# A change to a kernel

A Trainium2 kernel in raw Bass. Each change is traced through the code before it is run; then its result is given, and at the end why.

## The inputs

From the reference program:

~~~python
D_MODEL = 1024
BATCH = 1
SEQ = 1024
DEPTH = 1
DEC_BATCH = 1
DEC_SEQ = 512
PAST_LEN = 128
RWKV_HEAD = 64
RWKV_WIDTH = D_MODEL // 2
RWKV_HEADS = RWKV_WIDTH // RWKV_HEAD
DECAY_LORA = 64
ICLR_LORA = 64
GATE_LORA = 128
GN_EPS = 64e-5
MLA_HEADS = 8
QK_NOPE = 64
QK_ROPE = 32
V_HEAD = 64
Q_LORA = 768
KV_LORA = 256
ROPE_THETA = 10000.0
Q_BLOCK = 128
N_GROUPS = 4
EXPERTS_PER_GROUP = 8
N_EXPERTS = N_GROUPS * EXPERTS_PER_GROUP
TOP_K = 2
D_EXPERT = 256
MOE_BLOCK = 128
N_BRANCHES = 2
EPS = 1e-6
RWKV_COLS = 3 * RWKV_WIDTH + 2 * DECAY_LORA + 2 * ICLR_LORA + GATE_LORA
MLA_COLS = Q_LORA + KV_LORA + QK_ROPE
GATE_COLS = N_BRANCHES * D_MODEL
IN_COLS = RWKV_COLS + MLA_COLS + GATE_COLS
RWKV_SPLITS = (RWKV_WIDTH, 2 * RWKV_WIDTH, 3 * RWKV_WIDTH,
               3 * RWKV_WIDTH + DECAY_LORA, 3 * RWKV_WIDTH + 2 * DECAY_LORA,
               3 * RWKV_WIDTH + 2 * DECAY_LORA + ICLR_LORA,
               3 * RWKV_WIDTH + 2 * DECAY_LORA + 2 * ICLR_LORA)
~~~

The reference program's inputs, by name, type and shape:

~~~text
x_prompt: float32 [1, 1024, 1024]
x_sample: float32 [1, 512, 1024]
c_prompt: float32 [1, 1024]
c_sample: float32 [1, 1024]
w_ada: float32 [1, 1024, 6144]
b_ada: float32 [1, 6144]
norm1: float32 [1, 1024]
w_in: float32 [1, 1024, 5024]
shift_mu: float32 [1, 2, 1920]
decay_w0: float32 [1, 2, 512]
decay_up: float32 [1, 2, 64, 512]
iclr_a0: float32 [1, 2, 512]
iclr_up: float32 [1, 2, 64, 512]
gate_up: float32 [1, 128, 512]
k_k: float32 [1, 512]
k_a: float32 [1, 512]
r_k: float32 [1, 8, 64]
gn_w: float32 [1, 512]
gn_b: float32 [1, 512]
w_o_rwkv: float32 [1, 512, 1024]
q_a_norm: float32 [1, 768]
w_uq: float32 [1, 768, 768]
kv_a_norm: float32 [1, 256]
w_uk: float32 [1, 256, 512]
w_uv: float32 [1, 256, 512]
q_nope_norm: float32 [1, 64]
q_rope_norm: float32 [1, 32]
k_nope_norm: float32 [1, 64]
k_rope_norm: float32 [1, 32]
w_o_mla: float32 [1, 512, 1024]
b_merge: float32 [1, 2048]
w_out: float32 [1, 1024, 1024]
norm2: float32 [1, 1024]
w_rg: float32 [1, 1024, 4]
b_rg: float32 [1, 4]
w_re: float32 [1, 1024, 32]
b_re: float32 [1, 32]
w13: float32 [1, 32, 1024, 512]
w2: float32 [1, 32, 256, 1024]
~~~

## The kernel

This version passes the check below. Parts that the changes do not touch are left out, as marked.

~~~python
from contextlib import ExitStack
import numpy as np
import concourse.bass as bass
from concourse import mybir
ALU = mybir.AluOpType
ACT = mybir.ActivationFunctionType
AX = mybir.AxisListType
F32 = mybir.dt.float32
I32 = mybir.dt.int32
U32 = mybir.dt.uint32
F32R = mybir.dt.float32r
P = 128
D = 1024
DF = D // P
SEQS = (1024, 512)
TOK = sum(SEQS)
TT = TOK // P
NB = 512
NT = TOK // NB
# ... lines 20 to 28 left out
SHIFT1, SCALE1, GATE1, SHIFT2, SCALE2, GATE2 = range(6)
N_SHIFTED = 24
N_GATES = 16
class Chain:
    def __init__(self, eng, sem, base=0, i=None, per=0):
        self.eng, self.sem, self.base, self.i, self.per, self.n = eng, sem, base, i, per, 0
    def value(self):
        v = self.base + self.n
        return v if self.i is None else self.i * self.per + v
    def __call__(self, ins):
        self.n += 1
        ins.then_inc(self.sem, 1)
        self.eng.wait_ge(self.sem, self.value())
    def end(self):
        assert self.i is None or self.n == self.per, (self.n, self.per)
# ... lines 44 to 53 left out
    def sb(self, name, shape, dt=F32):
        return self.ctx.enter_context(self.nc.sbuf_tensor(name, shape, dt))
    def ps(self, name, shape, dt=F32):
        return self.ctx.enter_context(self.nc.psum_tensor(name, shape, dt))
    def sem(self, name):
        self.sems.append(self.nc.alloc_semaphore(name))
        return self.sems[-1]
def col(consts, name, k=0, n=None):
# ... lines 62 to 67 left out
def keep_busy(nc, consts, out, n):
    for _ in range(n):
        nc.tensor.matmul(out, consts["ident"][:], consts["p_end"][:].rearrange("p d f n -> p (d f n)"), start=True, stop=True)
# ... lines 71 to 92 left out
        pick = s.sb("mod_pick", [P, 2])
# ... lines 94 to 297 left out
def project_in_and_operands(nc, dram, consts, h_hi, h_lo):
# ... lines 299 to 301 left out
    with ExitStack() as ctx:
        s = Scope(nc, ctx)
        PAIRS = (N_SHIFTED + N_GATES) // 2
# ... lines 305 to 309 left out
        row = s.sb("p_row", [P, 2, TOK + 3])
# ... lines 311 to 322 left out
        WIDE = [P, RF, P]
# ... lines 324 to 326 left out
        e_in = [s.sb("e_in0", WIDE), th_w[1]]
        p_ex, p_inv = e_ex, e_in
        outs = s.sb("wkv_out", [P, 2, 2, RF, 4, CH])
        ps = s.ps("ps_in", [P, 2, NT, NB])
# ... lines 331 to 334 left out
        w_split = [s.sem(f"w_in_split{b}") for b in range(2)]
        w_loaded = [s.sem(f"w_in_loaded{b}") for b in range(2)]
        full = [[s.sem(f"in_full{b}{n}") for n in range(NT)] for b in range(2)]
        copied = [s.sem(f"in_copied{b}") for b in range(2)]
        mixed, mix_stored, ready, own = (s.sem("in_" + n) for n in ("mixed", "stored", "ready", "own"))
# ... lines 340 to 582 left out
        def _(dve):
# ... lines 584 to 608 left out
            def exponents(t, d):
                dve.wait_ge(m["thw_ready"], 2 * t + (d + 1))
                step(nc.vector.tensor_scalar(th_w[d][:], th_w[d][:], -0.5 * DECAY, -0.5 * DECAY, ALU.mult, ALU.add))
                flat = lambda x: x[:].rearrange("p f t -> p (f t)")
# ... lines 613 to 659 left out
HEADS = 8
BLK = 32
LEVELS = 5
def wkv_scan(nc, dram, consts):
    with ExitStack() as ctx:
# ... lines 665 to 672 left out
        blk = s.sb("block_selectors", [P, 4])
# ... lines 674 to 691 left out
        Q = s.ps("ps_wkv_q", [P, 2, 2, RF * CH])
        W = s.ps("ps_wkv_w", [P, H, CH])
        S = s.ps("ps_wkv_s", [P, 2, RF * CH])
        LV = s.ps("ps_wkv_levels", [P, 2, 2 * H, BLK])
        G = s.ps("ps_wkv_g", [P, 2, 512])
# ... lines 697 to 719 left out
        def decay(i, k, d, f):
            n, to = where(i + k, d), 1 - chunk(k, d)
# ... lines 722 to 1081 left out
        def _(dve):
# ... lines 1083 to 1090 left out
            def turned(dst, src):
                flat = lambda a: a.rearrange("p h t -> p (h t)")
# ... lines 1093 to 1180 left out
NOPE, ROPE = 64, 32
# ... lines 1182 to 1189 left out
def mla_project(nc, dram, consts):
    with ExitStack() as ctx:
# ... lines 1192 to 1298 left out
                mm = nc.tensor.matmul(ps_st[:, at:at + 1], lat_sum[:, t % 2, b], consts["ones"][:, 0:1], start=True, stop=True)
# ... lines 1300 to 1435 left out
        def _(pool):
            def rope_heads(t):
# ... lines 1438 to 1452 left out
                wide = [P, HEADS, ROPE]
# ... lines 1454 to 1568 left out
def attention(nc, dram, consts, om_t):
    with ExitStack() as ctx:
# ... lines 1571 to 1591 left out
        PAIRS = HEADS // 2
        K0, K1 = SEQS[0] // P, SEQS[1] // P
        rows = [(0, t, K0) for t in range(0, K0, QT)] + [(SEQS[0], K0 + t, K1) for t in range(0, K1, QT)]
        groups = [(pair,) + row for pair in range(PAIRS) for row in rows]
        of_group = lambda nk: [((j,), h) for j in range(QT) for h in range(2)] if nk == K0 else [(tuple(range(QT)), h) for h in range(2)]
        units = [(g,) + unit for g, group in enumerate(groups) for unit in of_group(group[3])]
        N, G = len(units), len(groups)
# ... lines 1599 to 1608 left out
        K, Q = 0, 1
        parts = [(0, h, kind, at) for h in range(2) for kind, at in ((K, half_0), (Q, half_0), (K, half_1))]
        split_at, needed = {}, {}
        for pair in range(PAIRS):
            own = [(1, 0, Q, half_1), (3, 1, Q, half_1), (5, 0, K, last), (7, 0, Q, last), (9, 1, K, last), (11, 1, Q, last)]
# ... lines 1614 to 1642 left out
        def _(pe):
            def scores(n):
# ... lines 1645 to 1650 left out
                for c in range(2):
                    row = P * (t + js[c % len(js)])
# ... lines 1653 to 1671 left out
            def values(g, i):
# ... lines 1673 to 1745 left out
        def _(dve):
# ... lines 1747 to 1768 left out
            def inverse(n):
# ... lines 1770 to 1778 left out
                    ins = nc.vector.tensor_scalar(inv_wide[:, g % 2, 2 * j + h], consts["ones"][:, 0:64], inv[:, n % 2, c:c + 1], None, ALU.mult)
# ... lines 1780 to 1799 left out
EXPERTS, GROUPS, PER_GROUP = 32, 4, 8
ROUTER = GROUPS + EXPERTS
def finish_and_merge(nc, dram, consts, om_t, merged):
    with ExitStack() as ctx:
# ... lines 1804 to 1807 left out
        GB, RB, PITCH = 4, 3, 4
# ... lines 1809 to 1814 left out
        gate = s.sb("branch_gate", [P, GB, NB])
# ... lines 1816 to 1821 left out
        ps = s.ps("ps_branch", [P, 2, NB])
# ... lines 1823 to 1828 left out
        g_in = [s.sem(f"fm_gate_in{b}") for b in range(GB)]
# ... lines 1830 to 1993 left out
        def _(dve):
# ... lines 1995 to 2060 left out
            for u in range(len(units)):
# ... lines 2062 to 2082 left out
                if u == half + 4:
# ... lines 2084 to 2092 stand in the diff
        w2 = consts["w2_tile"]
        w_now = w2[:].rearrange("p b k d -> p (b k) d")
        w_r = s.sb("w_router", [P, DF, ROUTER])
        b_r = s.sb("b_router", [P, ROUTER])
# ... lines 2097 to 2099 left out
        h2 = s.sb("h2_tile", [P, 2, D])
# ... lines 2101 to 2111 stand in the diff
        x1_stored = [s.sem(f"x1_stored{n}") for n in range(NT)]
# ... lines 2113 to 2157 left out
        def _(pool):
            pool.dma_start(norm2, dram["norm2"][:].partition_broadcast(P)).then_inc(m["norm_in"], 16)
            pool.wait_ge(consts["mod_stored"], 16 * TT)
            for q in range(2):
                for j, part in enumerate((GATE1, SHIFT2, SCALE2)):
                    row = (part * 2 + q) * DF
# ... lines 2164 to 2168 left out
        def _(pe):
            def part(t, n, k):
# ... lines 2171 to 2186 left out
            def turn(t):
# ... lines 2188 to 2192 left out
                mm.then_inc(m["t_full"], 1)
            def route(t):
                pe.wait_ge(m["t_copied"], t + 1)
                if t > 0:
                    pe.wait_ge(m["r_done"], t)
# ... lines 2198 to 2203 stand in the diff
            for t in range(2, TT):
                pe.wait_ge(m["staged"], t + 1)
                pe.wait_ge(m["x1_ready"], t - 1)
# ... lines 2207 to 2218 stand in the diff
                if t >= 2:
                    act.wait_ge(m["full"], t - 1)
                nc.scalar.copy(stage_hi[:, t % 2], tile(t)).then_inc(m["hi_ready"], 1)
            def copy_turned(t):
                act.wait_ge(m["t_full"], t + 1)
# ... lines 2224 to 2233 left out
            for t in range(TT):
# ... lines 2235 to 2244 left out
                nc.scalar.activation(st[:, b, 2:3], st[:, b, 1:2], ACT.Sqrt).then_inc(m["sqrt"], 1)
# ... lines 2246 to 2249 left out
        def _(dve):
# ... lines 2251 to 2259 stand in the diff
                dve.wait_ge(m["w_hi_ready"], k + 1)
                nc.vector.tensor_tensor(w_lo[:, k], w_now[:, k % 4], w_hi[:, k].bitcast(F32), ALU.subtract).then_inc(m["w_split"], 1)
            dve.wait_ge(m["norm_in"], 16)
            for q in range(2):
# ... lines 2264 to 2279 stand in the diff
                nc.vector.reciprocal(st[:, b, 2:3], st[:, b, 2:3]).then_inc(m["inverse"], 1)
                dve.wait_ge(m["inverse"], t + 1)
                if t == 0:
                    dve.wait_ge(m["gain2"], 2)
                nc.vector.scalar_tensor_tensor(out=by_chunk(h2[:, b]), in0=tile(t), scalar=st[:, b, 2:3], in1=by_chunk(rows[:, q, 2]),
                                               op0=ALU.mult, op1=ALU.mult).then_inc(m["h2_scaled"], 1)
                dve.wait_ge(m["h2_scaled"], t + 1)
# ... lines 2287 to 2298 stand in the diff
STATIC = OWN + 2
FAR = 1e30
TABLES = {}
_n = 0
for _name, _w in (("rank_groups", GROUPS), ("rank_experts", EXPERTS), ("full_at", TT - 1), ("expert_no", EXPERTS), ("over_no", OVER),
                  ("pick", TOP * TT), ("row_no", MB), ("block_no", BLOCKS), ("before", P)):
    TABLES[_name] = (_n, _w)
    _n += _w
NTABLES = _n
def route_and_experts(nc, dram, consts, merged, logits, weight):
    with ExitStack() as ctx:
        s = Scope(nc, ctx)
        G, E, T, F2, HK = GROUPS, EXPERTS, TT, D_EXPERT // P, DF // 2
        KT = TOP * T
        def table(name):
            first, width = TABLES[name]
            return consts["tables"][:, first:first + width]
        SLOTS = NT + 1
        raw = s.sb("w13_now", [P, DF, 2 * D_EXPERT])
        gates = s.sb("gate2_broadcast", [P, 2, D])
        row_gate = s.sb("row_gate", [P, 2, D])
        gate_part = consts["latents_then_v"]
        row_w = s.sb("row_weights", [P, BLOCKS, 2])
        row_w_now = s.sb("row_weights_now", [P, 2, 2])
        no_row = s.sb("no_row", [P, 1])
        w2 = consts["w2_tile"]
        xb = s.sb("xb", [P, 2, D])
        xt_hi, xt_lo = s.sb("xb_high", [P, 2, DF, P], F32R), s.sb("xb_low", [P, 2, DF, P], F32R)
        th = s.sb("gate_tanh", [P, D_EXPERT])
# ... lines 2328 to 2334 stand in the diff
        ps_h = [s.ps(f"ps_hidden{b}", [P, 2 * D_EXPERT]) for b in range(2)]
        ps_ht = s.ps("ps_hidden_t", [P, F2, P])
        ps_ids = s.ps("ps_ids", [P, 512])
        early = ExitStack()
        e = Scope(nc, early)
        first = e.sb("w13_first", [P, DF, 2 * D_EXPERT])
# ... lines 2341 to 2361 stand in the diff
        x_in, from_ready, to_ready, stored, weights_ready = (pair(n) for n in ("x_in", "from_ready", "to_ready", "stored", "weights_ready"))
# ... lines 2363 to 2384 left out
        def _(sp):
# ... lines 2386 to 2425 left out
                    load_w2(ts[b], b, e[b])
# ... lines 2427 to 2438 stand in the diff
                                        bounds_check=TOK - 1, oob_is_err=False).then_inc(x_in[b], 16)
# ... lines 2440 to 2451 left out
            for t in range(STATIC + 4):
# ... lines 2453 to 2459 stand in the diff
                    store(t - 4)
            def body(i, ts):
                for b in range(2):
                    pool.wait_ge(x_in[b], (OWN // 2) * 16 + 16 * i)
                    alone(pool, m["unread"])
                    nc.gpsimd.tensor_copy(from_now[:, b:b + 1], row_from[:, bass.ds(2 * i + (OWN + b), 1)]).then_inc(from_ready[b], 1)
# ... lines 2466 to 2475 left out
                for b in range(2):
                    pool.wait_ge(stored[0], (OWN // 2) * 16 + 16 * i + 16 * b)
                    alone(pool, m["unread"])
                    pool.wait_ge(stored[1], (OWN // 2) * 16 + 16 * i)
                    alone(pool, m["unread"])
                    nc.gpsimd.tensor_copy(to_now[:, b:b + 1], row_to[:, bass.ds(2 * i + (OWN + b), 1)]).then_inc(to_ready[b], 1)
# ... lines 2482 to 2484 left out
                    scatter(b, to_now[:, b:b + 1])
# ... lines 2486 to 2505 stand in the diff
                if not isinstance(t, int) or t >= 2:
                    pe.wait_ge(m["x_hi"], t - 1)
                    pe.wait_ge(m["x_lo"], t - 1)
# ... lines 2509 to 2512 left out
                for k in range(DF):
                    mm = nc.tensor.transpose(ps_xy[b][:, k // 4, P * (k % 4):P * (k % 4) + P], xb[:, b, P * k:P * k + P], consts["ident"][:])
                mm.then_inc(m["turned"], 1)
# ... lines 2516 to 2522 stand in the diff
                    if plain:
# ... lines 2524 to 2540 left out
            def out_of_hidden(t, b, x_turned):
# ... lines 2542 to 2544 left out
                pe.wait_ge(m["x_lo"], t + x_turned)
# ... lines 2546 to 2550 left out
            for t in range(STATIC):
# ... lines 2552 to 2557 stand in the diff
                turn_hidden(t)
            out_of_hidden(STATIC - 1, 1, 1)
# ... lines 2560 to 2566 left out
                    out_of_hidden(ts[b], b, 1)
# ... lines 2568 to 2576 stand in the diff
                if not isinstance(t, int) or t >= 2:
# ... lines 2578 to 2592 left out
            def gate(t, b):
                act.wait_ge(m["h_full"], t + 1)
                if not isinstance(t, int) or t >= 1:
                    act.wait_ge(m["hidden"], t)
                nc.scalar.activation(th[:], ps_h[b][:, 0:D_EXPERT], ACT.Tanh, scale=0.5).then_inc(m["tanh"], 1)
# ... lines 2598 to 2639 left out
            for b in range(2):
                act.wait_ge(stored[b], 8 * STATIC)
# ... lines 2642 to 2645 left out
        @block.vector
# ... lines 2647 to 2689 stand in the diff
            dve.wait_ge(m["ratio"], 1)
            do(V.tensor_scalar(part, ratio, 1.0, None, ALU.add))
            do(V.reciprocal(part, part))
# ... lines 2693 to 2705 stand in the diff
            do(V.tensor_tensor(away, ends, over, ALU.subtract))
            do(V.scalar_tensor_tensor(out=away, in0=away, scalar=float(OWN - 1), in1=table("expert_no"), op0=ALU.add, op1=ALU.subtract))
            do(V.tensor_tensor(prod, hot, each(away), ALU.mult))
            do(V.tensor_reduce(flat(shift), prod, AX.X, ALU.add))
            do(V.tensor_tensor(full_c, rank.unsqueeze(2).to_broadcast([P, KT, TT - 1]), table("full_at").unsqueeze(1).to_broadcast([P, KT, TT - 1]), ALU.is_ge))
            do(V.tensor_reduce(full, full_c, AX.X, ALU.add))
            do(V.scalar_tensor_tensor(out=row, in0=full, scalar=-float(MB), in1=rank, op0=ALU.mult, op1=ALU.add))
# ... lines 2713 to 2719 stand in the diff
                V.tensor_tensor(block_hot[:, c, 0], block_hot[:, c, 1], table("pick")[:, c].unsqueeze(2).to_broadcast([P, T, BLOCKS]), ALU.mult).then_inc(m["own"], 1)
                do.n += 1
                do(V.tensor_tensor(block_hot[:, c, 1], block_hot[:, c, 1], weight[:, k].unsqueeze(2).to_broadcast([P, T, BLOCKS]), ALU.mult))
# ... lines 2723 to 2748 stand in the diff
                    dve.sem_inc(m["x_lo"], 1)
                    return
                V.tensor_tensor(xt_lo[:, b].rearrange("p (a k) t -> p a (k t)", a=2), ps_xy[b][:],
                                xt_hi[:, b].bitcast(F32).rearrange("p (a k) t -> p a (k t)", a=2), ALU.subtract).then_inc(m["x_lo"], 1)
            def weights_low(t, b, h):
                dve.wait_ge(m["w_hi"], 2 * t - 2 * PLAIN + (h + 1))
                V.tensor_tensor(w_lo[b][:, ks(h)], w13_at[slot(t, b)][:, ks(h)], w_hi[b][:, ks(h)].bitcast(F32), ALU.subtract).then_inc(m["w_lo"], 1)
            def gate(t, b):
                dve.wait_ge(m["tanh"], t + 1)
                V.scalar_tensor_tensor(out=th[:], in0=th[:], scalar=1.0, in1=ps_h[b][:, 0:D_EXPERT], op0=ALU.add, op1=ALU.mult).then_inc(m["gated"], 1)
                dve.wait_ge(m["gated"], t + 1)
                if not isinstance(t, int) or t >= 1:
                    dve.wait_ge(m["ht_full"], t)
                V.scalar_tensor_tensor(out=hid[:], in0=th[:], scalar=0.5, in1=ps_h[b][:, D_EXPERT:2 * D_EXPERT], op0=ALU.mult,
                                       op1=ALU.mult).then_inc(m["hidden"], 1)
            def keep_output(t, b):
                dve.wait_ge(m["y_full"], t + 1)
                if not isinstance(t, int) or t >= 2:
# ... lines 2767 to 2780 stand in the diff
                    keep_output(t - 1, 1 - b)
            keep_output(STATIC - 1, 1)
# ... lines 2783 to 2793 left out
def encoder(nc, dram):
    with ExitStack() as ctx:
        s = Scope(nc, ctx)
        consts = {
            "cols": s.sb("cols", [P, NCOLS]),
            "ident": s.sb("ident", [P, P]),
            "ones": s.sb("ones", [P, P]),
            "mod": s.sb("mod", [P, 6, 2, DF]),
            "scale1": s.sb("scale1", [P, 2, DF]),
# ... lines 2803 to 2812 left out
        consts["latents_then_v"] = s.sb("latents_then_v", [P, 1024])
# ... lines 2814 to 2816 left out
        consts["w13_in"] = [[s.sem(f"moe_w13_in{n}{h}") for h in range(2)] for n in range(NT + 2)]
# ... lines 2818 to 2830 stand in the diff
        weight = s.sb("weight", [P, TOP, TT])
        route_and_experts(nc, dram, consts, merged, logits, weight)
INTERNAL = {
    "mod_rows": (96, P),
# ... lines 2835 to 2843 left out
def _tiles(w, width):
    K, M = w.shape
    return np.ascontiguousarray(w.reshape(K // P, P, M // width, width).transpose(2, 1, 0, 3))
def _lay_out(inputs):
    a = {k: np.asarray(v) for k, v in inputs.items()}
    one = {k: v[0] for k, v in a.items() if k not in ("x_prompt", "x_sample", "c_prompt", "c_sample")}
# ... lines 2850 to 2856 left out
    wide = np.zeros((D, P), w_in.dtype)
    wide[:, 64:96] = w_in[:, rw + q + kv:rw + q + kv + rope]
    out["w_in"] = _tiles(np.concatenate([w_in[:, :rw], wide, w_in[:, rw:rw + q + kv], w_in[:, rw + q + kv + rope:]], 1), P)
    def columns(v, width):
        v = v.reshape(-1)
        full = np.zeros((width, P), np.float32)
# ... lines 2863 to 2876 left out
def more_layouts(out, one):
# ... lines 2878 to 2889 left out
    tables = np.zeros((P, NTABLES), np.float32)
# ... lines 2891 to 2926 left out
    dram = {k: nc.dram_tensor(f"in_{k}", v.shape, mybir.dt.from_np(v.dtype), kind="ExternalInput").ap() for k, v in arrays.items()}
    for k, shape in INTERNAL.items():
        dram[k] = nc.dram_tensor(k, shape, INTERNAL_TYPES.get(k, F32), kind="Internal").ap()
# ... lines 2930 to 2934 left out
~~~

## The check

Each version is built for the chip and then run in the instruction-level simulator with its race detector on. The run must end, and the outputs must be finite and agree with the reference within bounds. A version can fail by a data race, a semaphore race, a deadlock, NaN or inf, wrong values, a read of memory that it has not written, or a refusal by the build. The simulator fills memory that was never written with NaN and refuses most reads of bytes that still belong to an earlier tile.

## Change 1, to the kernel above

~~~diff
--- before.py
+++ after.py
@@ -2084,9 +2084,24 @@
                     oa_low(1)
                 if u == half + 10:
                     oa_low(2)
+TOP = 2
+MB = P
+def routes_of(area):
+    at, out = 0, {}
+    for name, shape in (("hot", (TOP, TT, EXPERTS)), ("rank", (TOP, TT)), ("expert", (TOP, TT)), ("g_in", (TT, GROUPS)), ("ratio", (TT,)), ("counts", (EXPERTS,))):
+        n = int(np.prod(shape))
+        part = area[:, at:at + n]
+        if len(shape) == 3:
+            part = part.rearrange("p (k t e) -> p k t e", k=shape[0], t=shape[1])
+        elif len(shape) == 2:
+            part = part.rearrange("p (k t) -> p k t", k=shape[0])
+        out[name], at = part, at + n
+    return out
 def w13_slot(merged, n):
     return merged[:, :, NB * n:NB * n + NB]
 def output_and_router(nc, dram, consts, merged, logits):
+    G, E, T = GROUPS, EXPERTS, TT
+    own = consts["routes"]
     with ExitStack() as ctx:
         s = Scope(nc, ctx)
         w_hi, w_lo = s.sb("w_out_high", [P, DF, D], F32R), s.sb("w_out_low", [P, DF, D], F32R)
@@ -2101,11 +2116,22 @@
         h2_t = s.sb("h2_turned", [P, DF, P])
         st = s.sb("x1_stat", [P, 2, 3])
         norm2 = h2_t[:].rearrange("p k t -> p (k t)")
+        before, not_before = s.sb("before_high", [P, P], F32R), s.sb("not_before_high", [P, P], F32R)
+        hots = s.sb("tile_hots", [P, 2, E], F32R)
+        own_hot = s.sb("own_row_hot", [P, TOP, MB], F32R)
+        own_pick = s.sb("own_pick", [P, TOP, 2, E], F32R)
+        g_hot, g_far = s.sb("tile_group_hot", [P, G]), s.sb("tile_group_far", [P, G])
+        e_in, e_one = s.sb("tile_experts", [P, E]), s.sb("tile_expert_hot", [P, E])
+        best = s.sb("tile_best", [P, 5])
+        ranked_hot = s.sb("tile_ranked", [P, TOP, E])
+        own_place, own_vacant = s.sb("own_place", [P, E]), s.sb("own_vacant", [P, E])
         ps = [s.ps(f"ps_out{b}", [P, 2, 512]) for b in range(2)]
         ps_t = s.ps("ps_h2_t", [P, 2, 512])
         ps_r = s.ps("ps_router", [P, 512])
+        ps_own = s.ps("ps_own_rows", [P, 512])
+        own_ids, ranks = ps_own[:, 0:2 * E], ps_own[:, 256:256 + E]
         m = {n: s.sem("out_" + n) for n in ("router_in", "norm_in", "own", "gain2", "hi_ready", "staged", "full", "scaled", "x1_ready", "squared", "sqrt_in",
-                                            "sqrt", "inverse", "h2_scaled", "h2_ready", "t_full", "t_copied", "r_full", "r_done", "w_hi_ready", "w_split", "tables_in")}
+                                            "sqrt", "inverse", "h2_scaled", "h2_ready", "t_full", "t_copied", "r_full", "r_done", "w_hi_ready", "w_split", "tables_in", "before", "hots", "ranked", "own_hot", "own_full", "counted", "placed")}
         w_loaded = [s.sem(f"w_out_loaded{b}") for b in range(4)]
         x_loaded = [s.sem(f"out_x_loaded{b}") for b in range(2)]
         rows_loaded = [s.sem(f"out_rows{q}") for q in range(2)]
@@ -2198,6 +2224,16 @@
                 for k in range(DF):
                     mm = nc.tensor.matmul(ps_r[:, 0:ROUTER], h2_t[:, k], w_r[:, k], start=(k == 0), stop=(k == DF - 1))
                 mm.then_inc(m["r_full"], 1)
+            def rank(t):
+                pe.wait_ge(m["hots"], t + 1)
+                if t > 0:
+                    nc.tensor.matmul(ranks, not_before[:], hots[:, (t - 1) % 2], start=False, stop=True, skip_group_check=True)
+                nc.tensor.matmul(ranks, before[:], hots[:, t % 2], start=(t == 0), stop=True, skip_group_check=True).then_inc(m["ranked"], 1)
+            def own_rows(t):
+                pe.wait_ge(m["own_hot"], t + 1)
+                for k in range(TOP):
+                    mm = nc.tensor.matmul(own_ids, own_hot[:, k], own_pick[:, k].rearrange("p a e -> p (a e)"), start=False, stop=True, skip_group_check=True)
+                mm.then_inc(m["own_full"], 1)
             keep_busy(nc, consts, ps_t[:, 0, 0:2 * RF * TOK // CH], 10)
             first_tiles()
             turn(0)
@@ -2207,12 +2243,24 @@
                 half(t, 0)
                 if t == 2:
                     pe.wait_ge(m["router_in"], 32)
+                if t >= 4:
+                    own_rows(t - 4)
+                if t >= 3:
+                    rank(t - 3)
                 route(t - 2)
                 half(t, 1).then_inc(m["full"], 1)
                 turn(t - 1)
+            own_rows(TT - 4)
+            rank(TT - 3)
             route(TT - 2)
             turn(TT - 1)
             route(TT - 1)
+            for t in range(TT - 3, TT):
+                own_rows(t)
+                if t + 1 < TT:
+                    rank(t + 1)
+            pe.wait_ge(m["placed"], 1)
+            nc.tensor.matmul(ranks, not_before[:], hots[:, (TT - 1) % 2], start=False, stop=True, skip_group_check=True).then_inc(m["counted"], 1)
         @block.scalar
         def _(act):
             def stage_high(t):
@@ -2251,9 +2299,46 @@
             def stage_low(t):
                 dve.wait_ge(m["hi_ready"], t + 1)
                 nc.vector.tensor_tensor(stage_lo[:, t % 2], tile(t), stage_hi[:, t % 2].bitcast(F32), ALU.subtract).then_inc(m["staged"], 1)
+            V = nc.vector
+            do = Chain(dve, m["own"])
+            table = lambda name: consts["tables"][:, TABLES[name][0]:TABLES[name][0] + TABLES[name][1]]
+            by_group = lambda x: x.rearrange("p (g e) -> p g e", g=G)
+            to_group = lambda x: x.unsqueeze(2).to_broadcast([P, G, PER_GROUP])
             def keep_logits(t):
                 dve.wait_ge(m["r_full"], t + 1)
-                nc.vector.tensor_tensor(logits[:, t], ps_r[:, 0:ROUTER], b_r[:], ALU.add).then_inc(m["r_done"], 1)
+                V.tensor_tensor(logits[:], ps_r[:, 0:ROUTER], b_r[:], ALU.add).then_inc(m["r_done"], 1)
+                dve.wait_ge(m["r_done"], t + 1)
+            def first_of(hot, one, values, top, rank):
+                do(V.scalar_tensor_tensor(out=one, in0=values, scalar=top, in1=rank, op0=ALU.is_equal, op1=ALU.mult))
+                do(V.tensor_reduce(best[:, 4:5], one, AX.X, ALU.max))
+                do(V.tensor_scalar(hot, one, best[:, 4:5], None, ALU.is_equal))
+            def pick(t):
+                groups, experts = logits[:, 0:G], logits[:, G:G + E]
+                g_max, e_max, e_max2 = (best[:, n:n + 1] for n in range(3))
+                do(V.tensor_reduce(g_max, groups, AX.X, ALU.max))
+                do(V.tensor_scalar(own["g_in"][:, t], groups, g_max, None, ALU.subtract))
+                first_of(g_hot[:], g_hot[:], groups, g_max, table("rank_groups"))
+                do(V.tensor_scalar(g_far[:], g_hot[:], FAR, -FAR, ALU.mult, ALU.add))
+                do(V.tensor_tensor(by_group(e_in[:]), by_group(experts), to_group(g_hot[:]), ALU.mult))
+                do(V.tensor_tensor(by_group(e_in[:]), by_group(e_in[:]), to_group(g_far[:]), ALU.add))
+                do(V.tensor_reduce(e_max, e_in[:], AX.X, ALU.max))
+                first_of(own["hot"][:, 0, t], e_one[:], e_in[:], e_max, table("rank_experts"))
+                do(V.scalar_tensor_tensor(out=e_in[:], in0=own["hot"][:, 0, t], scalar=-3 * FAR, in1=e_in[:], op0=ALU.mult, op1=ALU.add))
+                do(V.tensor_reduce(e_max2, e_in[:], AX.X, ALU.max))
+                first_of(own["hot"][:, 1, t], e_one[:], e_in[:], e_max2, table("rank_experts"))
+                V.tensor_tensor(hots[:, t % 2], own["hot"][:, 0, t], own["hot"][:, 1, t], ALU.add).then_inc(m["hots"], 1)
+                do(V.tensor_tensor(own["ratio"][:, t:t + 1], e_max2, e_max, ALU.subtract))
+            def own_row(t):
+                hot = own["hot"][:, :, t]
+                dve.wait_ge(m["ranked"], t + 1)
+                do(V.tensor_tensor(ranked_hot[:], hot, ranks.unsqueeze(1).to_broadcast([P, TOP, E]), ALU.mult))
+                do(V.tensor_reduce(own["rank"][:, :, t], ranked_hot[:], AX.X, ALU.add))
+                for k in range(TOP):
+                    do(V.tensor_scalar(own_hot[:, k], table("row_no"), own["rank"][:, k, t:t + 1], None, ALU.is_equal))
+                do(V.tensor_scalar(own_pick[:, :, 0], hot, float(t), None, ALU.mult))
+                V.tensor_scalar(own_pick[:, :, 1], hot, table("pick")[:, 0:1], None, ALU.mult).then_inc(m["own_hot"], 1)
+                do(V.tensor_tensor(ranked_hot[:], hot, table("expert_no").unsqueeze(1).to_broadcast([P, TOP, E]), ALU.mult))
+                do(V.tensor_reduce(own["expert"][:, :, t], ranked_hot[:], AX.X, ALU.add))
             stage_low(0)
             stage_low(1)
             for k in range(DF):
@@ -2264,16 +2349,22 @@
                 dve.wait_ge(rows_loaded[q], 48)
                 nc.vector.tensor_tensor(rows[:, q, 2], rows[:, q, 2], norm2, ALU.mult).then_inc(m["gain2"], 1)
             dve.wait_ge(m["router_in"], 32)
+            dve.wait_ge(m["tables_in"], 16)
+            do(V.tensor_copy(before[:], table("before")))
+            do(V.tensor_scalar(not_before[:], table("before"), -1.0, 1.0, ALU.mult, ALU.add))
             for t in range(TT):
                 b, q = t % 2, seq(t)
+                if t >= 3:
+                    own_row(t - 3)
+                if t >= 2:
+                    keep_logits(t - 2)
+                    pick(t - 2)
                 dve.wait_ge(m["full"], t + 1)
                 nc.vector.tensor_tensor(tile(t).rearrange("p (a k) c -> p a k c", a=2), ps[b][:].rearrange("p a (k c) -> p a k c", c=P),
                                         rows[:, q, 0].rearrange("p (a k c) -> p a k c", a=2, c=P), ALU.mult).then_inc(m["scaled"], 1)
                 dve.wait_ge(m["scaled"], t + 1)
                 dve.wait_ge(x_loaded[b], 16 * (t // 2) + 16)
                 nc.vector.tensor_tensor(tile(t), tile(t), by_chunk(x[:, b]), ALU.add).then_inc(m["x1_ready"], 1)
-                if t >= 2:
-                    keep_logits(t - 2)
                 dve.wait_ge(m["squared"], t + 1)
                 nc.vector.tensor_scalar(st[:, b, 1:2], st[:, b, 0:1], 1.0 / D, EPS, ALU.mult, ALU.add).then_inc(m["sqrt_in"], 1)
                 dve.wait_ge(m["sqrt"], t + 1)
@@ -2287,12 +2378,22 @@
                 nc.vector.tensor_tensor(h2[:, b], h2[:, b], rows[:, q, 1], ALU.add).then_inc(m["h2_ready"], 1)
                 if t + 2 < TT:
                     stage_low(t + 2)
-            for t in range(TT - 2, TT):
-                keep_logits(t)
-            dve.wait_ge(m["tables_in"], 16)
-TOP = 2
+            keep_logits(TT - 2)
+            own_row(TT - 3)
+            pick(TT - 2)
+            own_row(TT - 2)
+            keep_logits(TT - 1)
+            pick(TT - 1)
+            own_row(TT - 1)
+            dve.wait_ge(m["own_full"], TT)
+            do(V.tensor_scalar(own_vacant[:], own_ids[:, E:2 * E], 0.5, float(2 * TOP * TOK), ALU.is_lt, ALU.mult))
+            do(V.scalar_tensor_tensor(out=own_place[:], in0=own_ids[:, 0:E], scalar=float(P), in1=own_vacant[:], op0=ALU.mult, op1=ALU.add))
+            do(V.scalar_tensor_tensor(out=own_place[:], in0=own_ids[:, E:2 * E], scalar=-1.0, in1=own_place[:], op0=ALU.add, op1=ALU.add))
+            V.tensor_copy(consts["row_from"][:, 0:E], own_place[:]).then_inc(m["placed"], 1)
+            dve.wait_ge(m["counted"], 1)
+            V.tensor_copy(own["counts"], ranks).then_inc(m["placed"], 1)
+            dve.wait_ge(m["placed"], 2)
 D_EXPERT = 256
-MB = P
 OWN = EXPERTS
 OVER = (TOK * TOP - 1) // MB // 2 * 2 + 2
 BLOCKS = OWN + OVER
@@ -2328,7 +2429,7 @@
         hid = s.sb("hidden", [P, D_EXPERT])
         hid_t = s.sb("hidden_turned", [P, 2, F2, P])
         yb = s.sb("yb_tile", [P, 2, D])
-        row_from, row_to = (s.sb("row_" + n, [P, BLOCKS], I32) for n in ("from", "to"))
+        own, row_from, row_to = consts["routes"], consts["row_from"], s.sb("row_to", [P, BLOCKS], I32)
         from_now, to_now = (s.sb(f"row_{n}_now", [P, 2], I32) for n in ("from", "to"))
         block_i = s.sb("over_experts", [P, OVER + 1], I32)
         ps_xy = [s.ps(f"ps_xy{b}", [P, 2, 512]) for b in range(2)]
@@ -2341,21 +2442,20 @@
         w13_at = [w13_slot(merged, n) for n in range(NT)] + [raw[:], first[:]]
         view = lambda name, *shape: e.sb("route_" + name, [P] + list(shape))[:]
         row_hot, block_hot = view("row_hot", KT, MB), view("block_hot", KT, 2, BLOCKS)
-        g_max, g_sum, p_grp, e_max, e_max2, ratio, part = (view(n, T) for n in ("gmax", "gsum", "pgrp", "emax", "emax2", "ratio", "part"))
-        g_exp, g_hot, g_far = (view(n, T, G) for n in ("gexp", "ghot", "gfar"))
-        e_in, value = (view(n, T, E) for n in ("ein", "value"))
-        hot, prod = (view(n, TOP, T, E) for n in ("hot", "prod"))
-        hots, sums = view("hots", T, E), view("sums", T + 1, E)
+        g_sum, p_grp, part = (view(n, T) for n in ("gsum", "pgrp", "part"))
+        prod = view("prod", TOP, T, E)
+        hot, g_exp, ratio = own["hot"], own["g_in"], own["ratio"]
+        rank, expert = (own[n].rearrange("p k t -> p (k t)") for n in ("rank", "expert"))
         over_c, over, ends, away = view("over_all", E, TT - 1), view("over", E), view("ends", E), view("away", E)
         ended, block_e = view("ended", OVER, E), view("block_e", OVER + 1)
-        rank, expert, shift, full, row, blk = (view(n, KT) for n in ("rank", "expert", "shift", "full", "row", "blk"))
+        shift, full, row, blk = (view(n, KT) for n in ("shift", "full", "row", "blk"))
         full_c = view("full_all", KT, TT - 1)
         place, place_part, vacant = (view(n, BLOCKS) for n in ("place", "place_part", "vacant"))
         early.close()
         w_hi, w_lo = [None, None], [None, None]
         for b in (1, 0):
             w_hi[b], w_lo[b] = s.sb(f"w13_high{b}", [P, DF, 2 * D_EXPERT], F32R), s.sb(f"w13_low{b}", [P, DF, 2 * D_EXPERT], F32R)
-        m = {n: s.sem("moe_" + n) for n in ("own", "g_in", "g_exp", "r_in", "ratio", "hots", "counted", "hot_rows", "ids_full", "ids", "blocks", "routed",
+        m = {n: s.sem("moe_" + n) for n in ("own", "g_exp", "ratio", "hot_rows", "ids_full", "ids", "blocks", "routed",
                                             "unread", "cleared", "turned", "x_hi", "x_lo", "w_hi", "w_lo", "h_full", "tanh", "gated", "hidden", "ht_full", "hid_t",
                                             "y_full", "y_kept", "gates_in", "row_weights", "part_weighed", "weighed", "row_gated")}
         pair = lambda n: [s.sem(f"moe_{n}{b}") for b in range(2)]
@@ -2427,12 +2527,7 @@
             over_pairs(sp, body)
         @block.gpsimd
         def _(pool):
-            nc.gpsimd.memset(xb[:], 0.0).then_inc(m["cleared"], 1)
-            for q in range(2):
-                row = (GATE2 * 2 + q) * DF
-                pool.dma_start(gates[:, q], dram["mod_rows"][row:row + DF, :].rearrange("f p -> (f p)").partition_broadcast(P)).then_inc(m["gates_in"], 16)
-            pool.wait_ge(m["cleared"], 1)
-            pool.wait_ge(m["ids"], 1)
+            pool.wait_ge(m["cleared"], 2)
             rows_at = lambda offset: bass.IndirectOffsetOnAxis(ap=offset.bitcast(U32), axis=0)
             def gather(b, offset):
                 pool.indirect_dma_start(out=xb[:, b], out_offset=None, in_=dram["h2"], in_offset=rows_at(offset),
@@ -2453,7 +2548,13 @@
                 if t < STATIC:
                     if t >= 2:
                         pool.wait_ge(m["turned"], t - 1)
+                    if t == OWN:
+                        pool.wait_ge(m["ids"], 1)
                     gather(t % 2, row_from[:, t:t + 1])
+                if t == 1:
+                    for q in range(2):
+                        line = (GATE2 * 2 + q) * DF
+                        pool.dma_start(gates[:, q], dram["mod_rows"][line:line + DF, :].rearrange("f p -> (f p)").partition_broadcast(P)).then_inc(m["gates_in"], 16)
                 if 3 <= t < STATIC + 3:
                     gate_rows(t - 3, (t - 3) % 2)
                 if t >= 4:
@@ -2486,20 +2587,15 @@
             over_pairs(pool, body)
         @block.tensor
         def _(pe):
-            pe.wait_ge(m["hots"], 1)
-            ranks, counts = ps_h[0][:, 0:T * E], ps_h[1][:, 0:E]
-            nc.tensor.matmul(ranks, table("before"), hots.rearrange("p t e -> p (t e)"), start=True, stop=False)
-            nc.tensor.matmul(ranks, consts["ones"][:], sums[:, 0:T].rearrange("p t e -> p (t e)"), start=False, stop=True)
-            nc.tensor.matmul(counts, consts["ones"][:], sums[:, T], start=True, stop=True).then_inc(m["counted"], 1)
             def keep_busy(n):
                 for _ in range(n):
                     nc.tensor.matmul(ps_xy[0][:, 0, 0:NTABLES], consts["ident"][:], consts["tables"][:], start=True, stop=True)
-            keep_busy(10)
-            for k in range(TOP):
-                pe.wait_ge(m["hot_rows"], k + 1)
-                for c in range(T * k, T * k + T):
-                    mm = nc.tensor.matmul(ps_ids[:, 0:2 * BLOCKS], row_hot[:, c], block_hot[:, c].rearrange("p a n -> p (a n)"), start=(c == 0), stop=(c == KT - 1))
-            mm.then_inc(m["ids_full"], 1)
+            def row_lists():
+                for k in range(TOP):
+                    pe.wait_ge(m["hot_rows"], k + 1)
+                    for c in range(T * k, T * k + T):
+                        mm = nc.tensor.matmul(ps_ids[:, 0:2 * BLOCKS], row_hot[:, c], block_hot[:, c].rearrange("p a n -> p (a n)"), start=(c == 0), stop=(c == KT - 1))
+                mm.then_inc(m["ids_full"], 1)
             keep_busy(6)
             def turn(t, b):
                 pe.wait_ge(x_in[b], turn_no(t, b))
@@ -2516,7 +2612,8 @@
             def into_hidden(t, b):
                 plain = isinstance(t, int) and t < PLAIN
                 pe.wait_ge(m["x_hi"], t + 1)
-                pe.wait_ge(m["x_lo"], t + 1)
+                if not plain:
+                    pe.wait_ge(m["x_lo"], t + 1)
                 if not isinstance(t, int) or t >= 2:
                     pe.wait_ge(m["hidden"], t - 1)
                 for h in range(2):
@@ -2552,6 +2649,8 @@
                 b = t % 2
                 if t + 1 < STATIC:
                     turn(t + 1, 1 - b)
+                if t == 1:
+                    row_lists()
                 into_hidden(t, b)
                 if t >= 1:
                     out_of_hidden(t - 1, 1 - b, 3 if t + 1 < STATIC else 1)
@@ -2568,9 +2667,7 @@
             over_pairs(pe, body)
         @block.scalar
         def _(act):
-            act.wait_ge(m["g_in"], 1)
             nc.scalar.activation(g_exp, g_exp, ACT.Exp).then_inc(m["g_exp"], 1)
-            act.wait_ge(m["r_in"], 1)
             nc.scalar.activation(ratio, ratio, ACT.Exp).then_inc(m["ratio"], 1)
             def rows_high(t, b):
                 act.wait_ge(m["turned"], t + 1)
@@ -2647,43 +2744,11 @@
         def _(dve):
             V = nc.vector
             do = Chain(dve, m["own"])
-            groups, experts = logits[:, :, 0:G], logits[:, :, G:G + E]
-            wide = lambda x, n: x.unsqueeze(2).to_broadcast([P, T, n])
-            do(V.tensor_reduce(g_max, groups, AX.X, ALU.max))
-            V.tensor_tensor(g_exp, groups, wide(g_max, G), ALU.subtract).then_inc(m["g_in"], 1)
-            def first_of(hot, values, best, rank, n):
-                do(V.tensor_tensor(hot, values, wide(best, n), ALU.is_equal))
-                do(V.tensor_tensor(hot, hot, rank.unsqueeze(1).to_broadcast([P, T, n]), ALU.mult))
-                do(V.tensor_reduce(part, hot, AX.X, ALU.max))
-                do(V.tensor_tensor(hot, hot, wide(part, n), ALU.is_equal))
-            first_of(g_hot, groups, g_max, table("rank_groups"), G)
-            do(V.tensor_scalar(g_far, g_hot, FAR, -FAR, ALU.mult, ALU.add))
-            for g in range(G):
-                part_e = slice(g * PER_GROUP, (g + 1) * PER_GROUP)
-                V.tensor_tensor(e_in[:, :, part_e], experts[:, :, part_e], g_hot[:, :, g:g + 1].to_broadcast([P, T, PER_GROUP]), ALU.mult).then_inc(m["own"], 1)
-                do.n += 1
-            dve.wait_ge(m["own"], do.n)
-            for g in range(G):
-                part_e = slice(g * PER_GROUP, (g + 1) * PER_GROUP)
-                V.tensor_tensor(e_in[:, :, part_e], e_in[:, :, part_e], g_far[:, :, g:g + 1].to_broadcast([P, T, PER_GROUP]), ALU.add).then_inc(m["own"], 1)
-                do.n += 1
-            dve.wait_ge(m["own"], do.n)
-            do(V.tensor_reduce(e_max, e_in, AX.X, ALU.max))
-            first_of(hot[:, 0], e_in, e_max, table("rank_experts"), E)
-            do(V.tensor_scalar(value, hot[:, 0], -3 * FAR, None, ALU.mult))
-            do(V.tensor_tensor(e_in, e_in, value, ALU.add))
-            do(V.tensor_reduce(e_max2, e_in, AX.X, ALU.max))
-            first_of(hot[:, 1], e_in, e_max2, table("rank_experts"), E)
-            do(V.tensor_tensor(hots, hot[:, 0], hot[:, 1], ALU.add))
-            do(V.memset(sums[:, 0], 0.0))
-            for j in range(T):
-                do(V.tensor_tensor(sums[:, j + 1], sums[:, j], hots[:, j], ALU.add))
-            dve.sem_inc(m["hots"], 1)
-            V.tensor_tensor(ratio, e_max2, e_max, ALU.subtract).then_inc(m["r_in"], 1)
+            for b in range(2):
+                V.memset(xb[:, b], 0.0).then_inc(m["cleared"], 1)
+            counts = own["counts"]
             each = lambda x: x.unsqueeze(1).unsqueeze(1).to_broadcast([P, TOP, T, E])
             flat = lambda x: x.rearrange("p (k t) -> p k t", k=TOP)
-            do(V.tensor_tensor(prod, hot, each(table("expert_no")), ALU.mult))
-            do(V.tensor_reduce(flat(expert), prod, AX.X, ALU.add))
             dve.wait_ge(m["g_exp"], 1)
             do(V.tensor_reduce(g_sum, g_exp, AX.X, ALU.add))
             do(V.reciprocal(p_grp, g_sum))
@@ -2693,13 +2758,6 @@
             do(V.tensor_tensor(weight[:, 0], p_grp, part, ALU.mult))
             do(V.tensor_tensor(weight[:, 1], weight[:, 0], ratio, ALU.mult))
             do(V.tensor_scalar(no_row[:], table("pick")[:, 0:1], -float(TOK + 1), None, ALU.add))
-            dve.wait_ge(m["counted"], 1)
-            ranks, counts = ps_h[0][:, 0:T * E], ps_h[1][:, 0:E]
-            for k in range(TOP):
-                V.tensor_tensor(prod[:, k], hot[:, k], ranks.rearrange("p (t e) -> p t e", t=T), ALU.mult).then_inc(m["own"], 1)
-                do.n += 1
-            dve.wait_ge(m["own"], do.n)
-            do(V.tensor_reduce(flat(rank), prod, AX.X, ALU.add))
             do(V.tensor_tensor(over_c, counts.unsqueeze(2).to_broadcast([P, E, TT - 1]), table("full_at").unsqueeze(1).to_broadcast([P, E, TT - 1]), ALU.is_gt))
             do(V.tensor_reduce(over, over_c, AX.X, ALU.add))
             do(V.tensor_tensor_scan(ends, consts["ones"][:, 0:E], over, 0.0, ALU.mult, ALU.add))
@@ -2713,7 +2771,7 @@
             do(V.tensor_tensor(shift, shift, full, ALU.add))
             do(V.scalar_tensor_tensor(out=shift, in0=full, scalar=1.0, in1=shift, op0=ALU.min, op1=ALU.mult))
             do(V.tensor_tensor(blk, expert, shift, ALU.add))
-            for k in range(TOP):
+            def block_rows(k):
                 c = slice(T * k, T * k + T)
                 do(V.tensor_tensor(block_hot[:, c, 1], blk[:, c].unsqueeze(2).to_broadcast([P, T, BLOCKS]),
                                    table("block_no").unsqueeze(1).to_broadcast([P, T, BLOCKS]), ALU.is_equal))
@@ -2723,26 +2781,27 @@
                 do(V.tensor_tensor(row_hot[:, c], row[:, c].unsqueeze(2).to_broadcast([P, T, MB]),
                                    table("row_no").unsqueeze(1).to_broadcast([P, T, MB]), ALU.is_equal))
                 dve.sem_inc(m["hot_rows"], 1)
-            dve.wait_ge(m["ids_full"], 1)
-            do(V.tensor_scalar(vacant, ps_ids[:, 0:BLOCKS], 0.5, None, ALU.is_lt))
-            do(V.scalar_tensor_tensor(out=place, in0=vacant, scalar=float(2 * TOK + 1), in1=ps_ids[:, 0:BLOCKS], op0=ALU.mult, op1=ALU.add))
-            do(V.tensor_scalar(place_part, place, float(TOK + 1), -float(TOK), ALU.is_ge, ALU.mult))
-            do(V.scalar_tensor_tensor(out=place, in0=place, scalar=-1.0, in1=place_part, op0=ALU.add, op1=ALU.add))
-            do(V.scalar_tensor_tensor(out=place, in0=vacant, scalar=float(TOK), in1=place, op0=ALU.mult, op1=ALU.add))
-            V.tensor_copy(row_from[:], place).then_inc(m["ids"], 1)
-            do(V.scalar_tensor_tensor(out=place_part, in0=vacant, scalar=no_row[:], in1=place, op0=ALU.mult, op1=ALU.add))
-            do(V.tensor_copy(row_to[:], place_part))
-            do(V.tensor_scalar(place_part, place, float(SEQS[0]), None, ALU.is_ge))
-            do(V.tensor_tensor(row_w[:, :, 1], place_part, ps_ids[:, BLOCKS:2 * BLOCKS], ALU.mult))
-            do(V.tensor_tensor(row_w[:, :, 0], ps_ids[:, BLOCKS:2 * BLOCKS], row_w[:, :, 1], ALU.subtract))
-            dve.sem_inc(m["row_weights"], 1)
-            do(V.tensor_tensor(ended, table("over_no").unsqueeze(2).to_broadcast([P, OVER, E]), ends.unsqueeze(1).to_broadcast([P, OVER, E]), ALU.is_ge))
-            do(V.tensor_reduce(block_e[:, 0:OVER], ended, AX.X, ALU.add))
-            do(V.tensor_scalar(block_e[:, 0:OVER], block_e[:, 0:OVER], float(E - 1), None, ALU.min))
-            do(V.tensor_copy(block_e[:, OVER:OVER + 1], ends[:, E - 1:E]))
-            V.tensor_copy(block_i[:], block_e).then_inc(m["blocks"], 1)
-            dve.wait_ge(m["blocks"], 1)
-            dve.sem_inc(m["routed"], 1)
+            def keep_lists():
+                dve.wait_ge(m["ids_full"], 1)
+                do(V.tensor_scalar(vacant, ps_ids[:, 0:BLOCKS], 0.5, None, ALU.is_lt))
+                do(V.scalar_tensor_tensor(out=place, in0=vacant, scalar=float(2 * TOK + 1), in1=ps_ids[:, 0:BLOCKS], op0=ALU.mult, op1=ALU.add))
+                do(V.tensor_scalar(place_part, place, float(TOK + 1), -float(TOK), ALU.is_ge, ALU.mult))
+                do(V.scalar_tensor_tensor(out=place, in0=place, scalar=-1.0, in1=place_part, op0=ALU.add, op1=ALU.add))
+                do(V.scalar_tensor_tensor(out=place, in0=vacant, scalar=float(TOK), in1=place, op0=ALU.mult, op1=ALU.add))
+                V.tensor_copy(row_from[:, OWN:BLOCKS], place[:, OWN:BLOCKS]).then_inc(m["ids"], 1)
+                do(V.scalar_tensor_tensor(out=place_part, in0=vacant, scalar=no_row[:], in1=place, op0=ALU.mult, op1=ALU.add))
+                do(V.tensor_copy(row_to[:], place_part))
+                do(V.tensor_scalar(place_part, place, float(SEQS[0]), None, ALU.is_ge))
+                do(V.tensor_tensor(row_w[:, :, 1], place_part, ps_ids[:, BLOCKS:2 * BLOCKS], ALU.mult))
+                do(V.tensor_tensor(row_w[:, :, 0], ps_ids[:, BLOCKS:2 * BLOCKS], row_w[:, :, 1], ALU.subtract))
+                dve.sem_inc(m["row_weights"], 1)
+                do(V.tensor_tensor(ended, table("over_no").unsqueeze(2).to_broadcast([P, OVER, E]), ends.unsqueeze(1).to_broadcast([P, OVER, E]), ALU.is_ge))
+                do(V.tensor_reduce(block_e[:, 0:OVER], ended, AX.X, ALU.add))
+                do(V.tensor_scalar(block_e[:, 0:OVER], block_e[:, 0:OVER], float(E - 1), None, ALU.min))
+                do(V.tensor_copy(block_e[:, OVER:OVER + 1], ends[:, E - 1:E]))
+                V.tensor_copy(block_i[:], block_e).then_inc(m["blocks"], 1)
+                dve.wait_ge(m["blocks"], 1)
+                dve.sem_inc(m["routed"], 1)
             def rows_low(t, b):
                 dve.wait_ge(m["x_hi"], t + 1)
                 if isinstance(t, int) and t < PLAIN:
@@ -2767,14 +2826,20 @@
                     dve.wait_ge(stored[b], turn_no(t, b) - 16)
                 dve.wait_ge(m["row_gated"], t + 1)
                 V.tensor_tensor(yb[:, b].rearrange("p (a x) -> p a x", a=2), ps_xy[b][:], row_gate[:, b].rearrange("p (a x) -> p a x", a=2), ALU.mult).then_inc(m["y_kept"], 1)
+            block_rows(0)
             rows_low(0, 0)
+            rows_low(1, 1)
+            gate(0, 0)
+            block_rows(1)
+            keep_lists()
             for t in range(STATIC):
                 b = t % 2
-                if t + 1 < STATIC:
+                if 1 <= t < STATIC - 1:
                     rows_low(t + 1, 1 - b)
                     if t + 1 >= PLAIN:
                         weights_low(t + 1, 1 - b, 1)
-                gate(t, b)
+                if t >= 1:
+                    gate(t, b)
                 if PLAIN <= t + 2 < STATIC:
                     weights_low(t + 2, b, 0)
                 if t >= 1:
@@ -2818,13 +2883,15 @@
         merged = s.sb("merged_t", [P, DF, TOK])
         consts["room"] = merged[:].rearrange("p k t -> p (k t)")
         mla_project(nc, dram, consts)
-        logits = s.sb("logits", [P, TT, ROUTER])
+        logits = s.sb("logits", [P, ROUTER])
         consts["tables"] = s.sb("tables", [P, NTABLES])
         with ExitStack() as inner:
             i = Scope(nc, inner)
             om_t = i.sb("om_t", [P, RF, TOK])
             attention(nc, dram, consts, om_t)
             finish_and_merge(nc, dram, consts, om_t, merged)
+        consts["routes"] = routes_of(consts["latents_then_v"][:])
+        consts["row_from"] = s.sb("row_from", [P, BLOCKS], I32)
         consts["w2_tile"] = s.sb("w2_tile", [P, 2, D_EXPERT // P, D])
         consts["w2_in"] = [s.sem(f"moe_w2_in{b}") for b in range(2)]
         output_and_router(nc, dram, consts, merged, logits)
~~~

### Trace

1. Hunks in order.
- `TOP`, `MB` move up. `routes_of` cuts `latents_then_v` into hot 768, rank 24, expert 24, g_in 48, ratio 12, counts 32: 908 of 1024 columns.
- `output_and_router` gains F32R tiles `before`, `not_before`, `hots`, `own_hot`, `own_pick`, fp32 work tiles, PSUM `ps_own` (`own_ids` columns 0:64, `ranks` 256:288) and seven semaphores.
- PE: `rank(t)`, `own_rows(t)`, a last matmul on `counted`.
- DVE: per-tile `keep_logits`, `pick`, `own_row`; `row_from[:, 0:E]` and `own["counts"]` at the end.
- `route_and_experts`: routing views removed; `xb` memset moves to DVE; pool waits `cleared` 2, waits `ids` only at `t == OWN`; `gates` DMA moves to `t == 1`.
- PE: `row_lists` at `t == 1`; `x_lo` wait dropped for plain blocks. ACT: `g_in`, `r_in` waits removed.
- DVE: `block_rows`, `keep_lists`, new prologue. `encoder`: `logits` is [P, 36]; `routes`, `row_from`.

2. PSUM space: `ps` 4 banks, `ps_t` 2, `ps_r` 1, `ps_own` 1, total 8 of 8. New SBUF is about 3.5 KiB per partition; the total cannot be formed from the printed lines.

3. Accumulation in `ps_own`. Do two groups in one bank clash? The Trainium skill, "PSUM — Partial Sum Buffer", states that a first matmul clears the written-bits of the whole bank on the quadrants written, and that later matmuls without the flag overwrite where the bit is clear. PE trip t=3 issues `rank(0)` with `start=(t == 0)`, 128 output partitions. Trip t=4 issues `own_rows(0)`: k=0 overwrites columns 0:64, k=1 adds. No further `start=True` reaches this bank. The columns are disjoint, which is the idiom that page allows. `before + not_before` is all ones, so `rank(t)` leaves the full counts of earlier tiles plus the prefix in tile t, and the last matmul leaves totals.

4. Bank conflict on `ps_own`, PE write against DVE read of `ranks` in `own_row(t)`.
- The read waits `ranked >= t+1`.
- `own_rows(t)` waits `own_hot >= t+1`, raised six instructions later, after the `do` waits of the read.
- `rank(t+1)` waits `hots >= t+2`; `pick(t+1)` follows `own_row(t)` on DVE, also in the tail (`own_row(9)`, `pick(10)`, `own_row(10)`, `pick(11)`).
- `own_rows(t-1)` precedes `rank(t)` on PE, and the same page says matmuls complete in program order, so `ranked >= t+1` covers it.
- Tail: DVE waits `own_full >= 12`, reads `own_ids`, raises `placed` 1; PE waits `placed` 1, DVE waits `counted` 1. Ordered.

5. Reuse of SBUF operands. `hots[:, t % 2]` is rewritten by `pick(t)`; its last reader is `rank(t-1)`, which `own_row(t-1)` has awaited just before. `own_hot`, `own_pick` are rewritten by `own_row(t)` after `ranked >= t+1`, which covers `own_rows(t-1)` by step 4. `before` is written under `do` ahead of `pick(0)`, and PE reads it behind `hots >= 1`. `logits` is written by `keep_logits(t)`; the readers in `pick(t-1)` all sit under `do`, and `dve.wait_ge(m["r_done"], t + 1)` guards the read.

6. Unwaited DVE instructions. `own_hot` is raised by the `own_pick[:, :, 1]` write, and the two earlier writes were already awaited by `do`. The `hots` add reads two awaited results. `best[:, 4:5]` is separate from `g_max`, `e_max`, `e_max2`. The value of `m["own"]`: `Chain` starts at base 0, and no other printed line of this function raises it; the pool lines 2164 to 2168 are left out. `gain2` is raised at `rows[:, q, 2] * norm2` on DVE itself.

7. Deadlock in the loop? PE trip t: waits `staged >= t+1`, `x1_ready >= t-1`, `own_hot >= t-3`, `hots >= t-2`, then `route(t-2)`, `full`, `turn(t-1)`. DVE trip t: `own_row(t-3)` needs `rank(t-3)` (PE trip t), `keep_logits(t-2)` needs `route(t-2)` (PE trip t), then `full >= t+1`.
- t=2: `route(0)` needs `t_copied` 1, from `turn(0)` before the loop, which needs DVE trip 0. `staged` 3 comes from the end of DVE trip 0. Free.
- t=3: `rank(0)` needs `pick(0)`, DVE trip 2. `route(1)` needs `turn(1)`, PE trip 2, and `r_done` 1, DVE trip 2.
- t=7: `own_rows(3)` needs `own_row(3)`, DVE trip 6; `rank(4)` needs `pick(4)`, trip 6; `staged` 8 is from trip 5.
- Tail: `own_rows(8)`, `rank(9)` need DVE trip 11. `route(10)` frees `keep_logits(10)`; `route(11)` needs `r_done` 11, given there. `own_rows(9)`, `rank(10)`, `own_rows(10)`, `rank(11)`, `own_rows(11)` alternate with the DVE tail. `own_full` reaches 12.
ACT waits on `full` and `t_full` trail these; part of its loop is left out.

8. Values of `row_from[:, 0:E]`. `own_hot` marks rows where rank equals `row_no`; ranks of 128 and above match nothing. A filled slot gives t·128 + pick[0] − 1. The old code takes `place − 1`, so column 0 of `pick` as partition + 1 agrees with it. A vacant slot gives 6144 − 1 = 6143, above `bounds_check=TOK - 1` with `oob_is_err=False`, so the memset zeros in `xb` stay. Innermost F32R matmul widths are 32 and 64.

9. Does anything overwrite the routes? `gate_part = consts["latents_then_v"]` is the same memory as `own["hot"]`, `rank`, `expert`, `g_in`, `ratio`, `counts`. Its writer is left out. It feeds from `row_w`, which is signalled by `row_weights` inside `keep_lists`. The last reads of the routes (`prod` from `hot`, `rank`, `blk` from `expert`, `weight` from `ratio`, `over_c` from `counts`) are `do` steps before `block_rows(0)`, hence before that signal. ACT's in-place `Exp` is awaited by DVE via `g_exp`, `ratio`. The removed `g_in`, `r_in` waits now cross the block boundary, as `logits` did.

10. The `early` scope. `early.close()` precedes allocation of `w_hi[1]`, `w_lo[1]`, `w_hi[0]`, `w_lo[0]`, which take the bytes of `first`, `row_hot`, `block_hot`, `place`. These are first written for blocks from `PLAIN` on. `weights_low` stands after `keep_lists()` in DVE order and waits `w_hi`; ACT's guard, on `routed` or otherwise, is left out. `routed` is still raised at the end of `keep_lists`.

11. Deadlock in the new prologue? PE: `turn(0)`, `turn(1)`, `into_hidden(0)`, `turn_hidden(0)`, `turn(2)`, `row_lists`. DVE: `block_rows(0)`, `rows_low(0)`, `rows_low(1)`, `gate(0)`, `block_rows(1)`, `keep_lists`. `turn(2)` into `ps_xy[0]` needs `x_hi`, `x_lo >= 1` and `gather(2)`, which needs `turned` 1. Pool issues `gather(3)` before `gate_rows(0)` blocks. `gate(0)` needs `tanh` 1 from `into_hidden(0)`. `hot_rows` 2 arrives without PE's later work, so `ids_full` follows. `out_of_hidden(0)` waits `x_lo >= 3`; `rows_low(2)` comes in DVE trip t=1, after `keep_lists`, needing only `x_hi` 3. No cycle on the printed lines, also if ACT waits on `row_weights` before `rows_high(2)`, since that signal does not need `rows_high(2)`.

12. Dropped `x_lo` wait: for `t < PLAIN`, `rows_low` only does `dve.sem_inc(m["x_lo"], 1)` and writes nothing. `ps_xy` keeps its guard `pe.wait_ge(m["x_lo"], t - 1)` in `turn`. Pool waits `cleared` 2 before its first gather; `row_from[:, OWN:]` is read behind `ids`. `row_to` is read by `store(0)`, which follows `gate_rows` on the pool and `keep_output(0)` on DVE, after `keep_lists`.

13. Weighing. No printed line gives a certain fault. The riskiest new access is DVE's read of `ranks` in the bank PE keeps writing, closed by `pe.wait_ge(m["hots"], t + 1)` and `pe.wait_ge(m["own_hot"], t + 1)`. Remaining risk lies in SBUF space and the left-out guards of steps 9 and 10. The forecast is a pass.

Verdict before the run: it passes the check (chance of passing: 62 in 100).

### Result

The version passed the check. It also gave the right result on a Trainium2 chip.

## Why change 1 passed

A near version failed with a data race:

~~~text
PsumBankConflict: PSUM bank conflict (core 0): DVE READ(ps_own_rows) and the earlier PE WRITE(ps_own_rows) both use PSUM bank 7, partitions 0-31, and nothing orders them: the earlier instruction is PE instruction #13759 and engine DVE is only synchronized with PE instructions through #13758.
Prior Instruction I-24499 :  PE Matmult out=[dt.float32@ps_own_rows_set+256:[[512, 128], [1, 32]]] in=[dt.float32r@tile_hots_set+32:[[64, 128], [1, 32]], dt.float32r@not_before_high_set:[[128, 128], [1, 128]]] start_tensor_calc=False stop_tensor_calc=True tile_size=(128, 128) tile_position=(0, 0)  update:S[out_counted]++1
[cut]
~~~

From that version to this one:

~~~diff
--- before.py
+++ after.py
@@ -2260,4 +2260,5 @@
                 if t + 1 < TT:
                     rank(t + 1)
+            pe.wait_ge(m["placed"], 1)
             nc.tensor.matmul(ranks, not_before[:], hots[:, (TT - 1) % 2], start=False, stop=True, skip_group_check=True).then_inc(m["counted"], 1)
         @block.scalar
~~~

The tightest place is `ps_own`: `own_ids` (columns 0:64) and `ranks` (256:288) share one bank that PE writes and DVE reads. The Trainium skill, "PSUM — Partial Sum Buffer", states that a PE write and a DVE read on one bank and quadrant collide even on disjoint columns. The message agrees: it blames the bank.

In the loop, `pe.wait_ge(m["hots"], t + 1)` and `pe.wait_ge(m["own_hot"], t + 1)` keep PE behind DVE's read of `ranks`. Neither puts the closing matmul, which raises `counted`, behind DVE's reads of `own_ids`. It follows `own_rows(11)` directly, and `own_full` reaching 12 releases DVE's three reads of `own_ids`. `pe.wait_ge(m["placed"], 1)` holds it back: `placed` is raised by the copy into `row_from[:, 0:E]`, which comes after those three `do` steps.

The near version lacks that one line. Its message names this matmul: I-24499 writes `ps_own_rows_set+256`, reads `tile_hots_set+32` (slot 11 % 2 = 1) and `not_before_high_set`, and updates `out_counted`. DVE is synchronised through #13758, the matmul before it, and not with #13759. The DVE read is cut from the message; it is likely the first one, `V.tensor_scalar(own_vacant[:], own_ids[:, E:2 * E], ...)`. The near version on a chip: not run.

The trace in hindsight. Step 4 decided it: its tail line names "PE waits `placed` 1", the line the near version lacks. Step 13 left that wait out of its ranking.

False: step 4, "raised six instructions later". After the read of `ranks` come the reduce, two `own_hot` writes and two `own_pick` writes, so the fifth raises `own_hot`. Step 6 likewise counts "two earlier writes" where the code has three: two to `own_hot` and one to `own_pick[:, :, 0]`. Step 8, "so the memset zeros in `xb` stay", holds only for the first gather into each of the two slots; from t=2 a vacant row can keep an earlier block's row, since no printed line clears `xb` again. Step 12, "`store(0)`, which follows `gate_rows`... and `keep_output(0)`", and steps 6, 7, 9, 10, 11 rested on left-out lines; step 8 inferred `pick` column 0.

The pass settles the SBUF space, the `own` count, the `gate_part` alias, the `early` scope and both deadlock questions for this run; the chip run confirms the values.

To carry over. When two regions of one PSUM bank are written by PE and read by DVE, check every matmul into that bank that DVE has not waited for before its reads of the other region, including one added after the loop, for a wait that follows those reads. Disjoint columns do not separate them.
